# A change to a kernel

A Trainium2 kernel in raw Bass. Each change is traced through the code before it is run; then its result is given, and at the end why.

## The inputs

From the reference program:

~~~python
D_MODEL = 1024
BATCH = 1
SEQ = 512
DEPTH = 1
MIX_WIDTH = D_MODEL
ATT_WIDTH = MIX_WIDTH // 2
GMLP_WIDTH = MIX_WIDTH - ATT_WIDTH
ATT_HEAD_DIM = 64
N_ATT_HEADS = ATT_WIDTH // ATT_HEAD_DIM
N_GMLP_GROUPS = 8
GMLP_GROUP_DIM = GMLP_WIDTH // N_GMLP_GROUPS
CHUNK = 128
Q_BLOCK = 128
D_FF = 2816
CONV_WIDTH = 3
EPS = 1e-6
Q_END = ATT_WIDTH
K_END = 2 * ATT_WIDTH
V_END = 3 * ATT_WIDTH
U_END = V_END + GMLP_WIDTH
G_END = U_END + GMLP_WIDTH
IN_COLS = G_END + N_ATT_HEADS
CHUNK_2 = 64
LEFT_CHUNKS = 8
BAND = (LEFT_CHUNKS + 1) * CHUNK_2
MLA_HEADS = 8
MLA_Q_RANK = 256
MLA_KV_RANK = 128
MLA_NOPE = 64
MLA_ROPE = 32
MLA_QK = MLA_NOPE + MLA_ROPE
MLA_V = 64
ROPE_THETA = 10000.0
CA_HEADS = 8
CA_HEAD_DIM = 64
REL_CLIP = 128
D_MIX = MLA_HEADS * MLA_V + CA_HEADS * CA_HEAD_DIM
D_IN = MLA_Q_RANK + MLA_KV_RANK + MLA_ROPE + 3 * CA_HEADS * CA_HEAD_DIM
N_MOD = 6
NEG_INF = -1e30
_drawn_inputs = setup_inputs
def setup_inputs(seed=0):
    out = dict(first_inputs(seed))
    for name, value in second_inputs(seed + 1).items():
        if name != "x":
            out[name + "_2"] = value
    return out
def setup_inputs(seed=0):
    import zlib
    import numpy as np
    out = dict(_drawn_inputs(seed))
    spreads = {}
    factors = {'norm_mix_g': 3.442,
     'gmlp_norm_g': 8.0,
     'norm_ffn_g': 4.451,
     'conv_b': 8.0,
     'g_attn_norm_2': 6.946,
     'g_q_latent_2': 8.0,
     'g_kv_latent_2': 5.34,
     'g_mla_q_2': 8.0,
     'g_mla_k_2': 8.0,
     'g_ca_q_2': 8.0,
     'g_ca_k_2': 8.0,
     'conv_b_2': 17.98,
     'g_mlp_norm_2': 6.337}
    for name, (base, spread) in spreads.items():
        noise = np.random.default_rng([zlib.crc32(name.encode()), seed]).standard_normal(out[name].shape)
        drawn = base * np.exp(spread * noise) if base else spread * noise
        out[name] = __import__('jax').numpy.asarray(drawn.astype(out[name].dtype))
    for name, factor in factors.items():
        out[name] = (out[name] * factor).astype(out[name].dtype)
    return out
~~~

## The kernel

This version passes the check below. Parts that the changes do not touch are left out, as marked.

~~~python
from contextlib import ExitStack
import numpy as np
import concourse.bass as bass
from concourse import mybir
ALU = mybir.AluOpType
ACT = mybir.ActivationFunctionType
F32 = mybir.dt.float32
F32R = mybir.dt.float32r
BF16 = mybir.dt.bfloat16
I32 = mybir.dt.int32
AX_X = mybir.AxisListType.X
P = 128
D = 1024
T = 512
KD = D // P
TB = T // P
HEADS = 8
HD = 64
PAIRS = HEADS // 2
# ... lines 20 to 36 left out
H = T // 2
ROW_PAD = 248
SMALL_PAD = 128
STREAM1 = [("ua", 1), ("vg", 2), ("ub", 1), ("f", 1), ("v", 2), ("qk", PAIRS), ("out", KD // 2), ("up", KF)]
STREAM2 = [("kvr", 1), ("ql", 1), ("cqk", PAIRS), ("cv", 2), ("mq", 1), ("mkv", 1), ("out", KD // 2), ("up", KF)]
# ... lines 42 to 67 left out
def build(nc, xT, cols_in, stream1, down1, stream2, down2, ada, c_row, w_spatial_T, b_spatial_rows, positions, rel_rows, outT):
    ctx = ExitStack()
    with ctx:
        def sem(name):
            return ctx.enter_context(nc.semaphore(name))
        def sb(name, shape, dt=F32, scope=ctx):
            return scope.enter_context(nc.sbuf_tensor(name, shape, dt))
# ... lines 75 to 98 left out
        scratch = [sb(f"scratch{s}", [P, T]) for s in range(4)]
        ss_acc = sb("ss_acc", [P, T])
        ss_final = sb("ss_final", [P, T])
        trig_room = ada_raw[:, :, :].rearrange("p k c -> p (k c)")
        q_trig, k_trig, ang, turn = [trig_room[:, T * b:T * b + T] for b in range(4)]
        pos_i = turn.bitcast(I32)
        def col(name, j=0):
            return cols[:, bass.ds(COLS[name][0] + j, 1)]
        def col_at(name, a, b):
            c = COLS[name][0]
            return cols[a:b, c:c + 1]
        with ExitStack() as s:
            acth = sb("acth", [P, KF, T], F32R, s)
            actl = sb("actl", [P, KF, T], F32R, s)
        with ExitStack() as s:
            v1 = sb("v1", [P, TB, 512], F32, s)
            u_sb = sb("u_sb", [P, 4, T], F32, s)
            q1 = sb("q1", [P, PAIRS, T], F32, s)
            k1 = sb("k1", [P, PAIRS, T], F32, s)
            dec_q = sb("dec_q", [P, T], F32R, s)
# ... lines 119 to 125 stand in the diff
            wsT = sb("wsT", [P, HEADS, P], F32, s)
            bsp = sb("bsp", [P, 4, P], F32, s)
            vsum = sb("vsum", [P, TB * HEADS], F32, s)
            vrs = sb("vrs", [P, TB * HEADS], F32, s)
            neg_max1 = sb("neg_max1", [P, 32], F32, s)
            row_sum1 = sb("row_sum1", [P, 32], F32, s)
            ident1 = sb("ident1", [P, P], F32, s)
            ident_b1 = sb("ident_b1", [P, P], BF16, s)
            causal_b = sb("causal_b", [P, P], BF16, s)
            sb("to_row1", [P, SMALL_PAD], F32, s)
            with ExitStack() as s2:
                vg = sb("vg", [P, TB, 512], F32, s2)
            with ExitStack() as s2:
                ol = sb("ol", [P, PAIRS, T], F32R, s2)
        with ExitStack() as s:
            qlh = sb("qlh", [P, 2, T], F32R, s)
            qll = sb("qll", [P, 2, T], F32R, s)
            kvh = sb("kvh", [P, T], F32R, s)
# ... lines 144 to 150 stand in the diff
            ident2 = sb("ident2", [P, P], F32, s)
            ident_b2 = sb("ident_b2", [P, P], BF16, s)
            flip = sb("flip", [P, P], F32, s)
            flip_r = sb("flip_r", [P, P], F32R, s)
            ones96 = sb("ones96", [P, P], F32, s)
            ones64 = sb("ones64", [P, P], F32, s)
            chunk_b = sb("chunk_b", [P, P], BF16, s)
            sb("to_row2", [P, SMALL_PAD], F32, s)
            sq2 = [sb(f"sq2{b}", [P, T], F32, s) for b in range(2)]
            sqk = [sb(f"sqk{b}", [P, T], F32, s) for b in range(2)]
            with ExitStack() as s2:
                cq = sb("cq", [P, PAIRS, T], F32, s2)
                ck = sb("ck", [P, PAIRS, T], F32, s2)
                rel = [sb(f"rel{b}", [P, T], F32, s2) for b in range(2)]
                rel_h = [sb(f"rel_h{b}", [P, T], F32R, s2) for b in range(4)]
                rel_l = [sb(f"rel_l{b}", [P, T], F32R, s2) for b in range(4)]
            with ExitStack() as s2:
                mq = sb("mq", [P, HEADS, T], F32, s2)
                mk = sb("mk", [P, HEADS, T], F32, s2)
        landed = [sem(f"landed{s}") for s in range(2)]
# ... lines 171 to 213 left out
        mixing.mm, mixing.bias, mixing.done = sems("mixing", "mm", "bias", "done")
        att = Stage()
        att.qk, att.max, att.exp, att.rinv, att.norm, att.pt, att.ptc, att.pv = sems("att", "qk", "max", "exp", "rinv", "norm", "pt", "ptc", "pv")
# ... lines 217 to 227 left out
        lat = Stage()
        lat.hi, lat.lo = sems("lat", "hi", "lo")
        P1 = {"u": [1, 2, 8, 9], "vg0": 3, "vg": [4, 5, 6, 7], "f": 10, "v0": 11, "v": [12, 13, 14, 15],
              "q": [16, 18, 20, 22], "k": [17, 19, 21, 23]}
        P2 = {"kv": 1, "rope": 2, "ql": [3, 4], "q": [5, 7, 9, 11], "k": [6, 8, 10, 12], "v0": 13, "v": [14, 15, 16, 17],
              "mq": [18 + 2 * x for x in range(HEADS)], "mk": [19 + 2 * x for x in range(HEADS)], "mv": [34, 35, 36, 37]}
        V2_BANKS = bank[4:6] + bank[0:2]
        MV_BANKS = bank[4:6] + bank[2:4]
        JOB_KV, JOB_QL = 0, 1
        def job_c(p, which):
            return 2 + 2 * p + which
        def job_m(hd, which):
            return 2 + 2 * PAIRS + 2 * hd + which
        N_SQ = {}
        for x in range(2 + 2 * PAIRS + 2 * HEADS):
            N_SQ[x] = x + 1 + (x >= JOB_QL)
        def c_bank(p):
            return (6, 4, 0)[p % 3]
        def m_bank(hd):
# ... lines 247 to 254 stand in the diff
        MIX_BANKS = [bank[4], bank[7], bank[5], bank[6]]
        FIRST_OUT = bank[2:4]
        OUT_BANKS = bank[3:7]
        PIECES = [(KD - 2, 0, OUT_BANKS[2]), (KD - 1, 0, OUT_BANKS[3]), (KD - 2, 1, OUT_BANKS[0]), (KD - 1, 1, OUT_BANKS[1])]
        WHOLE = KD - 2
        DOWN_PIECES = [bank[5], bank[7]]
        def unit(a, step):
            return a * STEPS + step
        def width(step):
            return P * (step % TB + 1)
        def scores_banks(a, V):
            if a == 0:
                return [bank[(2 * V + e) % 3] for e in range(2)]
            return [bank[b] for b in ((2, 3), (0, 1))[V % 2]]
        def head_tiles(a, p):
            if a == 0:
                return oh[:, p, :], ol[:, p, :]
            k = (None, 4, 0)[a] + p
            return xh[:, k, :], xl[:, k, :]
# ... lines 274 to 329 left out
        def _(pool):
# ... lines 331 to 366 left out
            def constant(ins):
                nonlocal made
                made += 1
                ins.then_inc(setup2, 1)
# ... lines 371 to 389 left out
            def rel_parts(hd):
                source, high, low = rel[hd % 2], rel_h[hd % 4], rel_l[hd % 4]
                pool.wait_ge(rel_landed[hd % 2], 32 * (hd // 2 + 1))
                if hd >= 4:
                    pool.wait_ge(att.qk, 2 * unit(1, TB * (hd // 2 - 1)))
# ... lines 395 to 406 left out
        def _(act):
# ... lines 408 to 419 left out
            def split_quarter(n, x, used, value):
# ... lines 421 to 424 left out
                ins = act.activation(wh[m % 2][:, w * x:w * x + w], raw[m % 2][:, w * x:w * x + w], ACT.Copy)
                if x == 3:
                    ins.then_inc(hi_done, 1)
# ... lines 428 to 433 left out
            def rsqrt(out, mean_of, width, eps, done, count, times=1):
                act.activation(out, mean_of, ACT.Ln, bias=eps[:, :], scale=float(times * times) / width).then_inc(done, 1)
                act.wait_ge(done, count + 1)
                act.activation(out, out, ACT.Exp, scale=-0.5).then_inc(done, 1)
# ... lines 438 to 440 left out
            def norm_high(norm, eps, shift=None, aside=()):
                for x in range(2 * KD):
# ... lines 443 to 445 left out
                    if x == KD - 1:
                        norm_rsqrt(norm, 1, eps)
                    act.wait_ge(norm.tmp, x + 1)
                    if shift is None:
                        act.activation(xh[:, k, half(j)], norm_tile(x), ACT.Copy).then_inc(norm.hi, 1)
                    else:
                        act.activation(xh[:, k, half(j)], norm_tile(x), ACT.Identity, bias=mod[:, shift, k:k + 1]).then_inc(norm.hi, 1)
            def heads_high(a, p):
                act.wait_ge(att.pv, unit(a, TB * (p + 1)))
                act.activation(head_tiles(a, p)[0], HEADS_BANKS[p % 2][:, :], ACT.Copy).then_inc(heads.hi, 1)
            def attend(a, prob, probT, neg_max, row_sum, col0, beside=None):
                for step in range(STEPS + LAG):
                    if beside is not None:
                        beside(step)
                    if TURN_LAG <= step < STEPS + TURN_LAG:
                        V, w = unit(a, step - TURN_LAG), width(step - TURN_LAG)
                        act.wait_ge(att.pt, V + 1)
                        if V >= 2:
                            act.wait_ge(att.pv, V - 1)
# ... lines 465 to 476 stand in the diff
                heads_high(a, PAIRS - 1)
            def piece(res, norm, x):
                m, j, _ = PIECES[x]
                square(norm, m, res.h, WHOLE + x + 1, WHOLE + x + 1, half(j))
            def residual_out(res, norm, base):
                for c in range(KD // 2):
                    if c < KD // 2 - 1:
                        for m in (2 * c, 2 * c + 1):
                            square(norm, m, res.h, m + 1, m + 1)
                        split_next(base + c, res.mm, 2 * c + 2)
                piece(res, norm, 0)
                piece(res, norm, 1)
                norm_rsqrt(norm, 0, eps_c)
                piece(res, norm, 2)
            def after_out(res, norm, base):
                return {3: lambda: piece(res, norm, 3)} | quarters(base + KD // 2 - 1, res.mm, WHOLE + len(PIECES))
            def residual_down(res, norm, base, aside=None):
                def tile(m, base, i=None):
                    for e in range(2):
# ... lines 496 to 506 left out
            def up(L, base):
                act.preload_act_table(ACT.Silu)
                with act.Fori(0, KF // 2) as i:
                    def start(r):
                        act.wait_ge(L.mm, i * 4 + (r + 1))
                        act.activation(scratch[r][:, :], bank[r][:, :], ACT.Identity, bias=col(L.b, i * 4 + r),
# ... lines 513 to 543 left out
            act.activation(csil[:, :], c_raw, ACT.Exp, scale=-1.0).then_inc(csil_done, 1)
            act.wait_ge(csil_done, 1)
            act.activation(csil[:, :], csil[:, :], ACT.Ln, bias=ones[:, 0:1]).then_inc(csil_done, 1)
            act.wait_ge(csil_done, 2)
            act.activation(csil[:, :], csil[:, :], ACT.Exp, scale=-1.0).then_inc(csil_done, 1)
# ... lines 549 to 566 left out
            act.activation(lf[0][:, :], bank[4][:, :], ACT.Abs, bias=col("b_forget")).then_inc(forget.act, 1)
            act.wait_ge(forget.act, 1)
            act.activation(lf[0][:, :], lf[0][:, :], ACT.Exp, scale=-1.0).then_inc(forget.act, 1)
            act.wait_ge(forget.act, 2)
            act.activation(lf[0][:, :], lf[0][:, :], ACT.Ln, bias=ones[:, 0:1]).then_inc(forget.act, 1)
# ... lines 572 to 580 left out
            def beside(step):
                p, x = step // TB + 1, step % TB
                if p < PAIRS and x == 1:
                    queries(p)
                if p < PAIRS and x == 3:
                    split_next(7 + p, p1.mm, P1["k"][p])
                t = step - (STEPS - TB - 1)
                if 0 <= t < 4:
                    act.wait_ge(p1.mm, P1["k"][PAIRS - 1])
                    act.wait_ge(mixing.done, t + 1)
                    act.activation(xh[:, 4 + t, :], scratch[t][:, :], ACT.Copy).then_inc(mix.hi, 1)
            attend(0, prob1, probT1, neg_max1, row_sum1, 0, beside)
# ... lines 593 to 595 left out
            def sines():
# ... lines 597 to 599 left out
                act.activation(q_trig[64:96, :], turn[64:96, :], ACT.Sin, bias=halfpi_c[64:96, :], scale=-1.0).then_inc(trig.act, 1)
                act.activation(k_trig[0:64, :], turn[0:64, :], ACT.Sin, bias=halfpi_c[0:64, :], scale=-1.0).then_inc(trig.act, 1)
# ... lines 602 to 627 left out
            def head_root(job, width, ss_bank, times=1):
# ... lines 629 to 632 left out
                act.activation(r[:, :], ss_bank[:, :], ACT.Ln, bias=(eps_c if times == 1 else eps64_c)[:, :],
                               scale=float(times * times) / width).then_inc(head.root, 1)
                act.wait_ge(head.root, job + 1)
                act.activation(r[:, :], r[:, :], ACT.Exp, scale=-0.5).then_inc(head.rstd, 1)
# ... lines 637 to 652 left out
            for p in range(PAIRS + 1):
                if p < PAIRS:
# ... lines 655 to 674 left out
            attend(1, prob2, probT2, neg_max2, row_sum2, 0, next_chunk)
# ... lines 676 to 691 left out
            attend(2, prob2, probT2, neg_max2, row_sum2, 2 * STEPS, next_chunks)
# ... lines 693 to 697 left out
        def _(dve):
            def ada_sum(a):
                dve.wait_ge(ada_landed, a * 16 + 16)
                if isinstance(a, int) and a < ADA_EARLY:
                    dve.tensor_tensor(ada_raw[:, :, :], ada_raw[:, :, :],
                                      csil[:, :].rearrange("p (e k) -> p e k", e=1).broadcast_to([P, ADA_TILES, D]),
                                      ALU.mult).then_inc(ada_scaled, 1)
                    dve.wait_ge(ada_scaled, a + 1)
                else:
                    dve.wait_ge(csil_moved, 2)
                    for e, c in enumerate(CSIL_HALVES):
                        part = ada_raw[:, :, T * e:T * e + T]
                        dve.tensor_tensor(part, part, c[:, :].rearrange("p (e k) -> p e k", e=1).broadcast_to([P, ADA_TILES, T]),
                                          ALU.mult).then_inc(ada_scaled, 1)
# ... lines 712 to 719 left out
            def norm_tiles(norm, scale, shift=None, aside=None):
                for x in range(2 * KD + 1):
                    if x == 3 and aside is not None:
                        aside()
                    if x < 2 * KD:
# ... lines 725 to 729 left out
                        dve.scalar_tensor_tensor(norm_tile(x), h[:, k, half(j)], scale(k), scratch[1][:, half(j)], ALU.mult, ALU.mult).then_inc(norm.tmp, 1)
# ... lines 731 to 738 left out
            def add_residual(res, m, b, value, gain, tokens=slice(0, T)):
# ... lines 740 to 742 left out
                else:
                    dve.scalar_tensor_tensor(h[:, m, tokens], b[:, tokens], mod[:, gain, bass.ds(m, 1)], h[:, m, tokens], ALU.mult, ALU.add).then_inc(res.h, 1)
# ... lines 745 to 764 left out
            def add_weighted(n, m, norm, tokens=slice(0, T)):
                dve.wait_ge(weighted_acc, n + 1)
                dve.wait_ge(norm.sq, n + 1)
                dve.scalar_tensor_tensor(ss_acc[:, tokens], scratch[0][:, tokens], final_w[:, bass.ds(m, 1)], ss_acc[:, tokens],
                                         ALU.mult, ALU.add).then_inc(weighted_acc, 1)
# ... lines 770 to 787 left out
            def up(L, ada_too):
                def four_tiles(i, ada_chunks):
                    def conv(r):
                        for tap in (1, 0):
# ... lines 792 to 796 left out
                            dve.scalar_tensor_tensor(scratch[r][:, d:T], bank[r][:, 0:T - d], col(L.w, i * 12 + (3 * r + tap)),
                                                     scratch[r][:, d:T], ALU.mult, ALU.add).then_inc(L.tap if tap else L.conv, 1)
                    def gated(r):
                        dve.wait_ge(L.conv, i * 4 + (r + 1))
                        dve.wait_ge(L.silu, i * 2 + (r - 1))
                        dve.tensor_tensor(scratch[r][:, :], scratch[r][:, :], scratch[r - 2][:, :], ALU.mult).then_inc(L.gated, 1)
                    def low(r):
                        dve.wait_ge(L.hi, i * 2 + (r - 1))
                        dve.tensor_tensor(actl[:, i * 2 + (r - 2), :], scratch[r][:, :], acth[:, i * 2 + (r - 2), :].bitcast(F32), ALU.subtract).then_inc(L.lo, 1)
                    if ada_chunks > 0:
                        ada_sum(i * 2 + 3)
                    conv(0)
                    conv(1)
                    if ada_chunks > 1:
                        ada_sum(i * 2 + 4)
                    conv(2)
                    gated(2)
                    conv(3)
                    gated(3)
                    low(2)
                    low(3)
                with dve.Fori(0, KF // 2 - 1) as i:
                    four_tiles(i, 2 if ada_too else 0)
                four_tiles(KF // 2 - 1, 1 if ada_too else 0)
            def heads_low(a, p):
                high, low = head_tiles(a, p)
# ... lines 823 to 829 stand in the diff
                        V, w, c = unit(a, step), width(step), col0 + 2 * step
                        if a == 0:
                            for e in range(2):
                                dve.wait_ge(att.qk, 2 * V + e + 1)
                                dve.tensor_reduce(neg_max[:, c + e:c + e + 1], scores_banks(a, V)[e][:, 0:w], AX_X, ALU.max, negate=True).then_inc(att.max, 1)
                        else:
                            b = (2, 0)[V % 2]
                            dve.wait_ge(att.qk, 2 * V + 2)
# ... lines 838 to 851 stand in the diff
            def mix_low(e0, count, tile0, source):
                for e in range(count):
                    dve.wait_ge(mix.hi, e0 + e + 1)
                    dve.tensor_tensor(xl[:, tile0 + e, :], source(e)[:, :], xh[:, tile0 + e, :].bitcast(F32), ALU.subtract).then_inc(mix.lo, 1)
            zero(norm_mix, ss_acc)
            def input_sums(j):
                for n in range(KD * j, KD * j + KD):
                    dve.wait_ge(norm_mix.acc, n + 1)
                    dve.wait_ge(norm_mix.sq, n + 1)
                    dve.tensor_tensor(ss_acc[:, half(j)], ss_acc[:, half(j)], sq_room(n), ALU.add).then_inc(norm_mix.acc, 1)
            input_sums(0)
            dve.wait_ge(cols_landed, 16)
            norm_tiles(norm_mix, lambda k: col("mix_g", k), None, lambda: input_sums(1))
            dve.wait_ge(csil_done, 3)
            dve.tensor_tensor(csil[:, :], csil[:, :], c_raw, ALU.mult).then_inc(csil_done, 1)
            dve.wait_ge(csil_done, 4)
            ada_sum(0)
            for t in range(TB):
                dve.wait_ge(p1.act, 3 + t)
                dve.tensor_tensor(scratch[2 + t % 2][:, :], vg[:, t, :], vg[:, t, :], ALU.mult).then_inc(gate.sq, 1)
# ... lines 872 to 881 left out
            dve.tensor_tensor_scan(dec_all[:, :], scratch[0][:, :], lf[1][:, :], 0.0, ALU.mult, ALU.add).then_inc(forget.dve, 1)
# ... lines 883 to 885 left out
            dve.tensor_scalar(dec_all[0:32, :], dec_q[0:32, :].bitcast(F32), -1.0, None, ALU.mult).then_inc(decay.dve, 1)
            dve.tensor_scalar(dec_all[32:64, :], lf[0][32:64, :], -1.0, None, ALU.mult).then_inc(decay.dve, 1)
# ... lines 888 to 890 left out
            dve.tensor_scalar(dec_q[0:64, :], dec_all[0:64, :], 0.0, 1.0, ALU.mult, ALU.add).then_inc(decay.dve, 1)
            dve.wait_ge(decay.dve, 6)
            dve.wait_ge(gate.rstd, 2)
            for t in range(TB):
                groups = vg[:, t, :].rearrange("p (g d) -> p g d", g=HEADS)
                dve.tensor_tensor(groups, groups,
                                  vrs[:, HEADS * t:HEADS * t + HEADS].rearrange("p (g c) -> p g c", c=1).broadcast_to([P, HEADS, HD]),
                                  ALU.mult).then_inc(gate.done, 1)
# ... lines 899 to 902 left out
            for t in range(4):
                dve.wait_ge(mixing.mm, t + 1)
                dve.scalar_tensor_tensor(scratch[t][:, :].rearrange("p (n i) -> p n i", n=TB), MIX_BANKS[t][:, :].rearrange("p (n i) -> p n i", n=TB),
                                         col("gmlp_g", t), bsp[:, t:t + 1, :].broadcast_to([P, TB, P]), ALU.mult, ALU.add).then_inc(mixing.bias, 1)
                dve.wait_ge(mixing.bias, t + 1)
                dve.tensor_tensor(scratch[t][:, :], scratch[t][:, :], u_sb[:, t, :], ALU.mult).then_inc(mixing.done, 1)
# ... lines 909 to 912 left out
            def decay_head(hd):
                if hd < HEADS:
                    dve.tensor_scalar(dec_k[hd % 4][:, :], dec_all[:, :], col("head_row", hd), None, ALU.mult).then_inc(decay.head, 1)
            decay_head(0)
            decay_head(1)
            def next_keys(step):
                p = step // TB + 1
                if p < PAIRS and step % TB == 3:
                    keys(p)
            def beside(step):
                if step % TB < 2:
                    decay_head(2 * (step // TB) + 2 + step % TB)
                t = step - (STEPS - TB)
                if 0 <= t < 4:
                    mix_low(t, 1, 4 + t, lambda e: scratch[t])
            attend(0, prob1, neg_max1, row_sum1, 0, next_keys, beside)
# ... lines 929 to 936 left out
            for j, g in enumerate(("attn2_g", "mlp2_g")):
                a = COLS[g][0]
                dve.scalar_tensor_tensor(modA[:, j, :], mod[:, 3 * j + 1, :], 1.0, cols[:, a:a + KD], ALU.add, ALU.mult).then_inc(mod_done, 1)
            a = COLS["final_g"][0]
            gains = cols[:, a:a + KD]
            dve.tensor_tensor(final_w[:, :], gains, gains, ALU.mult).then_inc(mod_done, 1)
            dve.wait_ge(mod_done, 4)
            dve.tensor_scalar(final_w[:, :], final_w[:, :], EPS, None, ALU.add).then_inc(mod_done, 1)
            dve.tensor_tensor(modA[:, 0, :], modA[:, 0, :], gains, ALU.mult).then_inc(mod_done, 1)
# ... lines 946 to 950 left out
            steps = [
                lambda: dve.tensor_copy(ang, pos_i),
                lambda: dve.tensor_scalar(ang, ang, col("inv_freq"), None, ALU.mult),
                lambda: dve.tensor_scalar(turn, ang, float(0.5 / np.pi), TURNS, ALU.mult, ALU.add),
                lambda: dve.tensor_scalar(turn, turn, -TURNS, None, ALU.add),
                lambda: dve.scalar_tensor_tensor(ang, turn, -C1, ang, ALU.mult, ALU.add),
                lambda: dve.scalar_tensor_tensor(ang, turn, -C2, ang, ALU.mult, ALU.add),
                lambda: dve.scalar_tensor_tensor(ang, turn, -C3, ang, ALU.mult, ALU.add),
# ... lines 959 to 964 left out
            def trig_rows():
                dve.wait_ge(trig.act, 5)
                dve.wait_ge(trig.dve, 9)
                dve.tensor_scalar(q_trig, q_trig, col("mq_g"), col("q_sign"), ALU.mult, ALU.mult).then_inc(trig.row, 1)
                dve.tensor_scalar(k_trig, k_trig, col("mkr_g"), col("k_sign"), ALU.mult, ALU.mult).then_inc(trig.row, 1)
# ... lines 970 to 973 left out
            dve.tensor_tensor(k_rope[64:P, :], bank[1][64:P, :], k_trig[64:P, :], ALU.mult).then_inc(rope.dve, 1)
            dve.tensor_tensor(turn[64:P, :], bank[1][0:64, :], k_trig[0:64, :], ALU.mult).then_inc(rope.dve, 1)
# ... lines 976 to 981 left out
            dve.scalar_tensor_tensor(r[:, :], bank[0][:, :], col("kvl_g"), r[:, :], ALU.mult, ALU.mult).then_inc(head.pre, 1)
            r = head_rstd(JOB_QL)
            for t in range(2):
                dve.scalar_tensor_tensor(scratch[2 + t][:, :], bank[2 + t][:, :], col("ql_g", t), r[:, :], ALU.mult, ALU.mult).then_inc(head.pre, 1)
# ... lines 986 to 991 left out
            for k in range(KD):
                dve.scalar_tensor_tensor(h[:, k, :], h[:, k, :], col("final_g", k), ss_acc[:, :], ALU.mult, ALU.mult).then_inc(norm_final.tmp, 1)
            for p in range(PAIRS):
                for which, (out, g) in enumerate(((cq, "cq_g"), (ck, "ck_g"))):
                    r = head_rstd(job_c(p, which))
                    dve.scalar_tensor_tensor(out[:, p, :], bank[c_bank(p) + which][:, :], col(g), r[:, :], ALU.mult, ALU.mult).then_inc(head.done, 1)
# ... lines 998 to 1000 left out
            attend(1, prob2, neg_max2, row_sum2, 0)
# ... lines 1002 to 1004 left out
            for hd in range(HEADS):
# ... lines 1006 to 1010 left out
                dve.tensor_tensor(mq[:, hd, :], tile[:, :], q_trig, ALU.mult).then_inc(head.pre, 1)
                dve.wait_ge(head.pre, 4 + 2 * hd)
                dve.tensor_tensor(mq[:, hd, :], mq[:, hd, :], r[:, :], ALU.mult).then_inc(head.done, 1)
                tile = bank[m_bank(hd) + 1]
                r = head_rstd(job_m(hd, 1))
                dve.scalar_tensor_tensor(mk[0:64, hd, :], tile[0:64, :], col_at("mk_g", 0, 64), r[0:64, :], ALU.mult, ALU.mult).then_inc(head.pre, 1)
                dve.tensor_tensor(mk[64:P, hd, :], k_rope[64:P, :], r[64:P, :], ALU.mult).then_inc(head.done, 1)
            attend(2, prob2, neg_max2, row_sum2, 2 * STEPS)
# ... lines 1019 to 1024 left out
        def _(pe):
            def split_product(out, lhs, rhs, first, last):
                for n, (a, b) in enumerate(((0, 0), (0, 1), (1, 0))):
                    ins = pe.matmul(out, lhs[a], rhs[b], start=first and n == 0, stop=last and n == 2)
                return ins
# ... lines 1030 to 1033 left out
            def features_tile(out, slot, e, tokens=slice(0, T), inputs=inputs):
                for k in range(KD):
                    a = PAIR_COLS * k + P * e
                    ins = split_product(out[:, tokens], weights(slot, a, a + P), inputs(k, tokens.start, tokens.stop), k == 0, k == KD - 1)
                return ins
            def normed_pair(banks, slot, mm, norm, aside):
                for j in range(2):
                    for k in range(KD):
# ... lines 1042 to 1044 left out
                        for e in range(2):
                            a = PAIR_COLS * k + P * e
                            ins = split_product(banks[e][:, half(j)], weights(slot, a, a + P), inputs(k, H * j, H * j + H), k == 0, k == KD - 1)
                            if j == 1 and k == KD - 1:
                                ins.then_inc(mm, 1)
            def tokens_tiles(banks, order, slots, n0, mm, ready=None):
                for c in range(2):
                    pe.wait_ge(lo_done, n0 + c + 1)
                    for t in order:
                        if c == 0 and ready is not None:
                            ready(t)
                        for kk in range(4):
                            k = 4 * c + kk
                            ins = split_product(banks[t][:, :], inputs(k, P * t, P * t + P), weights(slots[c], 512 * kk, 512 * kk + 512),
                                                k == 0, k == KD - 1)
                        if c == 1 or t == order[-1]:
                            ins.then_inc(mm, 1)
            def norm_sum(norm, j, acc, count):
                pe.wait_ge(acc, count)
                pe.matmul(SS_BANKS[j][:, half(j)], ones[:, :], ss_acc[:, half(j)], start=True, stop=True).then_inc(norm.ss, 1)
            def attend(a, ready, scores, bias, v, prob, probT, ident, beside=None):
                for step in range(STEPS + LAG):
                    if step < STEPS:
# ... lines 1068 to 1078 stand in the diff
                    if beside is not None:
                        beside(step)
                    if TURN_LAG <= step < STEPS + TURN_LAG:
                        V, i = unit(a, step - TURN_LAG), (step - TURN_LAG) % TB
                        pe.wait_ge(att.norm, 2 * V + 2)
                        if V >= 1:
# ... lines 1085 to 1091 stand in the diff
                        pe.wait_ge(att.ptc, V + 1)
                        if p >= 2 and i == 0:
                            pe.wait_ge(heads.lo, PAIRS * a + p - 1)
                        for j in range(i + 1):
                            for e in range(2):
                                r, c = HD * e, HD * (2 * p + e)
                                ins = pe.matmul(HEADS_BANKS[p % 2][r:r + HD, P * i:P * i + P], v[:, j, c:c + HD],
                                                probT[V % 2][:, e, P * j:P * j + P], start=j == 0, stop=j == i)
                        ins.then_inc(att.pv, 1)
            def mixed(a, k, t0=0, t1=T):
                if k >= PAIRS:
                    return inputs(k, t0, t1)
                high, low = head_tiles(a, k)
                return high[:, t0:t1], low[:, t0:t1]
            def first_out(base, a, k):
                for e in range(2):
                    c = PAIR_COLS * k + P * e
                    ins = split_product(FIRST_OUT[e][:, :], weights(base % 2, c, c + P), mixed(a, k), k == PAIRS, k == PAIRS - 1)
                return ins
            def out_begins(base, a, step):
                if step < STEPS:
                    return
                if step == STEPS:
                    pe.wait_ge(lo_done, base + 1)
                    if a == 0:
                        pe.wait_ge(mix.lo, 4)
# ... lines 1118 to 1125 stand in the diff
                    ins = first_out(base, a, k)
                    if k == PAIRS - 1:
                        ins.then_inc(res.mm, 2)
                def inputs(k, t0, t1):
                    return mixed(a, k, t0, t1)
                for m in range(2, WHOLE):
                    n = base + m // 2
                    if m % 2 == 0:
                        pe.wait_ge(lo_done, n + 1)
                    if m >= 4:
                        pe.wait_ge(res.h, m - 2)
                    features_tile(OUT_BANKS[m % 4], n % 2, m % 2, inputs=inputs).then_inc(res.mm, 1)
                n = base + WHOLE // 2
                pe.wait_ge(lo_done, n + 1)
                for x, (m, j, b) in enumerate(PIECES):
                    pe.wait_ge(res.h, WHOLE - 3 + x)
                    if x == 3:
                        norm_sum(norm, 0, norm.acc, WHOLE + 3)
                    features_tile(b, n % 2, m % 2, half(j), inputs).then_inc(res.mm, 1)
            def residual_down(L, res, base, norm):
                def two_tiles(i, first=False):
                    m0, c0 = (0, base) if first else (2, base + 4)
                    for r in range(2):
                        for e in range(2):
# ... lines 1150 to 1153 left out
                            for kk in range(KF // 2):
# ... lines 1155 to 1157 left out
                                ins = split_product(bank[4 + r][:, :], weights(slot, P * kk, P * kk + P), (acth[:, k, :], actl[:, k, :]),
                                                    k == 0, k == KF - 1)
                            ins.then_inc(res.mm, 1)
# ... lines 1161 to 1168 left out
                for m, j, e in ((KD - 2, None, 0), (KD - 2, None, 1), (KD - 1, 1, 0), (KD - 1, 0, 0), (KD - 1, 0, 1), (KD - 1, 1, 1)):
# ... lines 1170 to 1176 left out
                    for kk in range(KF // 2):
# ... lines 1178 to 1180 left out
                        ins = split_product(out[:, tokens], weights(n % 2, P * kk, P * kk + P), (acth[:, k, tokens], actl[:, k, tokens]),
                                            k == 0, k == KF - 1)
                    if (j, e) != (1, 0):
                        ins.then_inc(res.mm, 1)
# ... lines 1185 to 1227 left out
            for t in range(4):
                for c in range(TB):
                    for g in (2 * t, 2 * t + 1):
                        a = HD * (g % 2)
                        ins = pe.matmul(MIX_BANKS[t][a:a + HD, P * c:P * c + P], vg[:, c, HD * g:HD * g + HD], wsT[:, g, :], start=True, stop=True)
                ins.then_inc(mixing.mm, 1)
# ... lines 1234 to 1238 left out
            def next_pair(quarter):
                p, e, k0 = quarter // 4 + 1, quarter % 4 // 2, 4 * (quarter % 2)
                if p >= PAIRS:
# ... lines 1242 to 1246 left out
                elif k0 == 0:
                    pe.wait_ge(p1.act, 9 + p)
                for k in range(k0, k0 + 4):
                    a = PAIR_COLS * k + P * e
                    ins = split_product(NEXT_BANK[:, :], weights(n % 2, a, a + P), inputs(k), k == 0, k == KD - 1)
                    if k == KD - 1:
                        ins.then_inc(p1.mm, 1)
# ... lines 1254 to 1273 left out
            attend(0, forgetting_ready, forgetting, decays, v1, prob1, probT1, ident1, beside)
# ... lines 1275 to 1278 left out
            def head_sum(job, out, ones_of, squares):
                pe.wait_ge(head.sq, N_SQ[job])
                for n, sq in enumerate(squares):
                    ins = pe.matmul(out[:, :], ones_of[:, :], sq[:, :], start=n == 0, stop=n == len(squares) - 1)
                ins.then_inc(head.ss, 1)
# ... lines 1284 to 1300 left out
            for p in range(PAIRS):
                n = BASE2["cqk"] + p
                pe.wait_ge(lo_done, n + 1)
                for which in range(2):
                    if p == 0 and which == 0:
                        pe.wait_ge(norm_final.rstd, 1)
                    elif p == 1:
                        pe.wait_ge(head.root, which + 1)
                    elif p == 2:
                        pe.wait_ge(lat.lo, 3)
                        pe.wait_ge(rope.dve, 2)
                    elif p == 3:
# ... lines 1313 to 1319 left out
            def pairs_taken(t):
                if t == 2:
                    pair_sums(PAIRS - 1)
# ... lines 1323 to 1325 left out
            def chunked_ready(step):
                if step == 0:
                    pe.wait_ge(head.root, job_c(PAIRS - 1, 1) + 1)
                if step == 1:
                    pe.wait_ge(head.done, 2 * PAIRS)
                    pe.wait_ge(p2.dve, TB)
            def chunked(p, i, e, out, w):
                pe.matmul(out[:, 0:w], cq[rows(e), p, P * i:P * i + P], ck[rows(e), p, 0:w], start=True, stop=False)
            def relative(p, i, e, out, w):
                hd = 2 * p + e
                if i == 0:
                    pe.wait_ge(rel_low, hd + 1)
                pe.matmul(out[:, 0:w], flip_r[:, :], rel_h[hd % 4][:, T - w:T], start=False, stop=False)
                return pe.matmul(out[:, 0:w], flip_r[:, :], rel_l[hd % 4][:, T - w:T], start=False, stop=True)
            nq, nk = BASE2["mq"], BASE2["mkv"]
            def mla_head(hd):
                if hd == 0:
                    pe.wait_ge(lo_done, nk + 1)
                    pe.wait_ge(att.exp, 2 * unit(1, STEPS - 1))
                if hd == 1:
                    pe.wait_ge(att.exp, 2 * unit(1, STEPS))
                if hd >= 3:
                    pe.wait_ge(head.done, 2 * PAIRS + 2 * (hd - 2))
                for k in range(2):
                    a = 1024 * k + P * hd
                    ins = split_product(bank[m_bank(hd)][:, :], weights(nq % 2, a, a + P), (qlh[:, k, :], qll[:, k, :]), k == 0, k == 1)
# ... lines 1352 to 1359 stand in the diff
                split_product(MV_BANKS[t][:, :], (kvh[:, P * t:P * t + P], kvl[:, P * t:P * t + P]), weights(nk % 2, 1024, 1536),
                              True, True).then_inc(p2.mm, 1)
            for hd in range(1, HEADS + 1):
                if 2 <= hd < HEADS:
                    mla_head(hd)
                if hd == HEADS:
                    mla_values(0)
                    mla_values(1)
                for which in range(2):
                    x = job_m(hd - 1, which)
                    if hd == 1:
                        pe.wait_ge(heads.lo, 2 * PAIRS)
                    if hd >= 2:
                        pe.wait_ge(head.root, x - 1)
                    head_sum(x, bank[6 + which], ones96, [(sq2, sqk)[which][(hd - 1) % 2]])
            mla_values(2)
            mla_values(3)
            def latent_ready(step):
                if step == 0:
                    pe.wait_ge(p2.dve, 2 * TB)
                if step == 1:
                    pe.wait_ge(head.done, 2 * PAIRS + 2 * HEADS)
# ... lines 1382 to 1387 left out
            attend(2, latent_ready, latent, chunk_mask, v2, prob2, probT2, ident2, lambda step: out_begins(BASE2["out"], 2, step))
# ... lines 1389 to 1406 left out
def kernel(**inputs):
    import concourse.bacc as bacc
# ... lines 1409 to 1415 left out
    qk = np.concatenate([np.concatenate([w[:, P * p:P * p + P], w[:, 512 + P * p:512 + P * p + P]], 1) for p in range(PAIRS)], 1)
# ... lines 1417 to 1423 left out
    cqk = np.concatenate([np.concatenate([ca[:, P * p:P * p + P], ca[:, 512 + P * p:512 + P * p + P]], 1) for p in range(PAIRS)], 1)
# ... lines 1425 to 1461 left out
    half = ROPE // 2
    inv = np.power(f32(ROPE_THETA), -np.arange(half, dtype=f32) / f32(half)).astype(f32)
    features("inv_freq", np.tile(inv, P // half))
    sign = np.concatenate([-np.ones(half, f32), np.ones(half, f32)])
    scale = f32(MLA_QK ** -0.5)
    features("q_sign", np.concatenate([np.ones(96, f32), sign]) * scale)
    features("k_sign", np.concatenate([np.ones(64, f32), sign, sign]))
    packed = np.concatenate([parts[name].astype(f32) for name in COLS], 1)
    distance = np.clip(T - 1 - np.arange(REL_LEN), -REL_CLIP, REL_CLIP)
    arrays = {
        "xT": f["x"][0].T,
        "cols_in": packed,
        "stream1": stream1,
        "down1": down_chunks(f["w_down"][0]),
        "stream2": stream2,
        "down2": down_chunks(f["w_down_2"][0]),
        "ada": f["w_ada_2"][0].T.reshape(N_ADA, ADA_TILES, P, D).transpose(0, 2, 1, 3).reshape(N_ADA * P, ADA_TILES * D),
        "c_row": f["c_2"].reshape(1, D),
        "w_spatial_T": f["w_spatial"][0].transpose(2, 0, 1).reshape(P, HEADS * P),
        "b_spatial_rows": np.repeat(f["b_spatial"][0].reshape(4, 2, 1, P), HD, axis=2).transpose(1, 2, 0, 3).reshape(P, 4 * P),
# ... lines 1482 to 1488 stand in the diff
        args[name] = nc.dram_tensor(name, a.shape, mybir.dt.from_np(a.dtype), kind="ExternalInput").ap()
    outT = nc.dram_tensor("outT", (D, T), F32, kind="ExternalOutput").ap()
    build(nc, **args, outT=outT)
    r = run_bass_kernel_spmd(nc, [arrays], core_ids=[0])
    return np.ascontiguousarray(r.results[0]["outT"].T).reshape(1, T, D)
~~~

## The check

Each version is built for the chip and then run in the instruction-level simulator with its race detector on. The run must end, and the outputs must be finite and agree with the reference within bounds. A version can fail by a data race, a semaphore race, a deadlock, NaN or inf, wrong values, a read of memory that it has not written, or a refusal by the build. The simulator fills memory that was never written with NaN and refuses most reads of bytes that still belong to an earlier tile.

## Change 1, to the kernel above

~~~diff
--- before.py
+++ after.py
@@ -119,7 +119,7 @@
             dec_all = sb("dec_all", [P, T], F32, s)
             dec_k = [sb(f"dec_k{b}", [P, T], F32R, s) for b in range(4)]
             lf = [sb(f"lf{b}", [P, T], F32, s) for b in range(2)]
-            prob1 = [sb(f"prob1{b}", [P, 2, T], F32, s) for b in range(3)]
+            prob1 = [sb(f"prob1{b}", [P, 2, T], F32, s) for b in range(4)]
             probT1 = [sb(f"probT1{b}", [P, 2, T], F32, s) for b in range(2)]
             oh = sb("oh", [P, PAIRS, T], F32R, s)
             csil = sb("csil", [P, D], F32, s)
@@ -144,7 +144,7 @@
             kvl = sb("kvl", [P, T], F32R, s)
             k_rope = sb("k_rope", [P, T], F32, s)
             v2 = sb("v2", [P, TB, 512], F32, s)
-            prob2 = [sb(f"prob2{b}", [P, 2, T], F32, s) for b in range(3)]
+            prob2 = [sb(f"prob2{b}", [P, 2, T], F32, s) for b in range(4)]
             probT2 = [sb(f"probT2{b}", [P, 2, T], F32, s) for b in range(2)]
             neg_max2 = sb("neg_max2", [P, 64], F32, s)
             row_sum2 = sb("row_sum2", [P, 64], F32, s)
@@ -247,8 +247,8 @@
             return (2, 0, 4)[hd % 3]
         STEPS = PAIRS * TB
         NORM_LAG = 1
-        TURN_LAG = 2
-        LAG = 3
+        TURN_LAG = 3
+        LAG = 4
         NEXT_BANK = bank[3]
         TURN_BANKS = psum[:, 4:6, :]
         HEADS_BANKS = bank[6:8]
@@ -465,12 +465,12 @@
                         act.activation(probT[V % 2][:, :, 0:w], TURN_BANKS[:, :, 0:w], ACT.Copy).then_inc(att.ptc, 1)
                     if step < STEPS:
                         V, w = unit(a, step), width(step)
-                        if V >= 3:
-                            act.wait_ge(att.pt, V - 2)
+                        if V >= 4:
+                            act.wait_ge(att.pt, V - 3)
                         for e in range(2):
                             c = col0 + 2 * step + e
                             act.wait_ge(att.max, 2 * V + e + 1)
-                            act.activation(prob[V % 3][:, e, 0:w], scores_banks(a, V)[e][:, 0:w], ACT.Exp, bias=neg_max[:, c:c + 1],
+                            act.activation(prob[V % 4][:, e, 0:w], scores_banks(a, V)[e][:, 0:w], ACT.Exp, bias=neg_max[:, c:c + 1],
                                            scale=1.0, accum_out=row_sum[:, c:c + 1]).then_inc(att.exp, 1)
                     if step > TB + LAG - 1 and (step - LAG) % TB == 0:
                         heads_high(a, (step - LAG) // TB - 1)
@@ -823,7 +823,7 @@
                 dve.wait_ge(heads.hi, PAIRS * a + p + 1)
                 dve.tensor_tensor(low, HEADS_BANKS[p % 2][:, :], high.bitcast(F32), ALU.subtract).then_inc(heads.lo, 1)
             def attend(a, prob, neg_max, row_sum, col0, before=None, beside=None):
-                for step in range(STEPS + NORM_LAG):
+                for step in range(STEPS + LAG):
                     if step < STEPS:
                         if before is not None:
                             before(step)
@@ -838,14 +838,14 @@
                             dve.tensor_reduce(neg_max[:, c:c + 2], psum[:, b:b + 2, 0:w], AX_X, ALU.max, negate=True).then_inc(att.max, 2)
                         if beside is not None:
                             beside(step)
-                    if step >= NORM_LAG:
+                    if NORM_LAG <= step < STEPS + NORM_LAG:
                         v = step - NORM_LAG
                         V, w, c = unit(a, v), width(v), col0 + 2 * v
                         dve.wait_ge(att.exp, 2 * V + 2)
                         dve.reciprocal(row_sum[:, c:c + 2], row_sum[:, c:c + 2]).then_inc(att.rinv, 1)
                         dve.wait_ge(att.rinv, V + 1)
-                        dve.tensor_scalar(prob[V % 3][:, 0, 0:w], prob[V % 3][:, 0, 0:w], row_sum[:, c:c + 1], None, ALU.mult).then_inc(att.norm, 1)
-                        dve.tensor_scalar(prob[V % 3][:, 1, 0:w], prob[V % 3][:, 1, 0:w], row_sum[:, c + 1:c + 2], None, ALU.mult).then_inc(att.norm, 1)
+                        dve.tensor_scalar(prob[V % 4][:, 0, 0:w], prob[V % 4][:, 0, 0:w], row_sum[:, c:c + 1], None, ALU.mult).then_inc(att.norm, 1)
+                        dve.tensor_scalar(prob[V % 4][:, 1, 0:w], prob[V % 4][:, 1, 0:w], row_sum[:, c + 1:c + 2], None, ALU.mult).then_inc(att.norm, 1)
                     if step > TB + LAG and (step - LAG - 1) % TB == 0:
                         heads_low(a, (step - LAG - 1) // TB - 1)
                 heads_low(a, PAIRS - 1)
@@ -1068,11 +1068,11 @@
                         V, p, i, w = unit(a, step), step // TB, step % TB, width(step)
                         outs = scores_banks(a, V)
                         ready(step)
+                        if a == 0 and step:
+                            pe.wait_ge(att.exp, 2 * V - 1)
+                        elif step >= 2:
+                            pe.wait_ge(att.exp, 2 * V - 2)
                         for e in range(2):
-                            if a == 0 and 2 * V + e >= 3:
-                                pe.wait_ge(att.exp, 2 * V + e - 2)
-                            elif a > 0 and step >= 2:
-                                pe.wait_ge(att.exp, 2 * V - 2)
                             scores(p, i, e, outs[e], w)
                         for e in range(2):
                             bias(p, i, e, outs[e], w).then_inc(att.qk, 1)
@@ -1085,7 +1085,7 @@
                             pe.wait_ge(att.ptc, V)
                         for e in range(2):
                             for j in range(i + 1):
-                                ins = pe.transpose(TURN_BANKS[:, e, P * j:P * j + P], prob[V % 3][:, e, P * j:P * j + P], ident[:, :])
+                                ins = pe.transpose(TURN_BANKS[:, e, P * j:P * j + P], prob[V % 4][:, e, P * j:P * j + P], ident[:, :])
                         ins.then_inc(att.pt, 1)
                     if step >= LAG:
                         V, p, i = unit(a, step - LAG), (step - LAG) // TB, (step - LAG) % TB
@@ -1118,8 +1118,7 @@
                     else:
                         pe.wait_ge(heads.lo, PAIRS * a)
                     pe.wait_ge(att.exp, 2 * unit(a, STEPS - 1))
-                for k in ((4, 5), (6,), (7,))[step - STEPS]:
-                    first_out(base, a, k)
+                first_out(base, a, PAIRS + step - STEPS)
             def residual_out(res, norm, base, a):
                 for k in range(PAIRS):
                     pe.wait_ge(heads.lo, PAIRS * a + k + 1)
@@ -1352,8 +1351,8 @@
                 ins.then_inc(p2.mm, 1)
                 split_product(bank[m_bank(hd) + 1][:, :], weights(nk % 2, P * hd, P * hd + P), (kvh[:, :], kvl[:, :]), True, True).then_inc(p2.mm, 1)
             def first_heads(step):
-                if step in (STEPS, STEPS + 1):
-                    mla_head(step - STEPS)
+                if step in (STEPS + 1, STEPS + 2):
+                    mla_head(step - STEPS - 1)
             attend(1, chunked_ready, chunked, relative, v2, prob2, probT2, ident2, first_heads)
             def mla_values(t):
                 pe.wait_ge(head.done, 2 * PAIRS + 2 * (6 + t // 2))
@@ -1482,7 +1481,7 @@
         "positions": f["positions_2"].reshape(1, T).astype(np.int32),
         "rel_rows": f["rel_bias_2"][0][:, distance + REL_CLIP],
     }
-    nc = bacc.Bacc("TRN2", target_bir_lowering=False, num_devices=1, dynamic_dma_scratch_size=4096)
+    nc = bacc.Bacc("TRN2", target_bir_lowering=False, num_devices=1, dynamic_dma_scratch_size=2048)
     args = {}
     for name, a in arrays.items():
         a = arrays[name] = np.ascontiguousarray(a)
~~~

### Trace

1. The diff, in order.
 - `prob1`, `prob2`: 3 to 4 buffers of [P, 2, 512] F32, 4096 bytes per partition more in each of two scopes.
 - `TURN_LAG` 2 to 3 and `LAG` 3 to 4: PE, ACT and DVE loops, banks 4 to 7.
 - ACT `attend`: `V >= 4`, `att.pt` wait `V - 3`, `prob[V % 4]`.
 - DVE `attend`: range `STEPS + LAG`, a bounded normalise guard, `prob[V % 4]`.
 - PE `attend`: the `att.exp` waits move out of the `e` loop; transposes read `prob[V % 4]`.
 - `out_begins`: one `first_out` per step.
 - `first_heads`: steps 17 and 18 instead of 16 and 17.
 - `dynamic_dma_scratch_size` 4096 to 2048.

2. Does each index of `prob` agree, and is reuse guarded? The ACT writer, DVE normaliser and PE transpose all use V % 4. The Exp of unit V reuses unit V-4's buffer and runs `act.wait_ge(att.pt, V - 3)`. One `att.pt` per unit means V-3 counts units 0 to V-4. At V=4 the wait is 1 (unit 0); V=5 waits 2; V=20 waits 17 (unit 16); V=47 waits 44 (unit 43). Unit V-4's in-place normalise precedes its transpose through `att.norm, 2 * V + 2`. At V=16 the buffer is `prob2` and the wait of 13 is merely conservative. Closed by the pt wait.

3. PE score waits for a=0. The banks are `(2 * V + e) % 3`. Score n = 2V+e reuses score n-3's bank, so exp count n-2 is needed: 2V-2 for e=0 and 2V-1 for e=1. The merged wait is 2V-1.
 - V=1: wait 1. Score 2 takes fresh bank 2, score 3 reuses bank 0 of score 0.
 - V=2: wait 3. Scores 4 and 5 reuse banks 1 and 2 of scores 1 and 2.
 - V=15: wait 29, covering scores 27 and 28.
 Each Exp waits for `att.max`, so the DVE reader of the bank is finished too. For a>0 the wait 2V-2 covers unit V-2, whose bank pair is reused, and a=0 step 0 falls through an `elif` that is false. The old e=1 wait already preceded both `att.qk` increments, because the bias loop follows both scores; raising e=0's wait to it withholds no signal. Covered.

4. Can the deeper pipeline lock? PE step s does scores s, `beside`, transpose s-3, product s-4. ACT step s copies turn s-3, then does Exp s. DVE step s does maxima s, then normalise s-1.
 - s=3: PE scores for a=0 need exp 5, made at ACT step 2, before any turn copy. Transpose 0 needs norm 2 (DVE step 1).
 - s=4: PE needs exp 7 from ACT step 3, which first copies unit 0 after PE step 3's transpose. Product 0 needs ptc 1, the same copy.
 - s=10: scores need exp 19 (ACT step 9); that step needs pt 7 from PE step 9 and pv 5, made at PE step 8.
 - s=19: no scores or transpose of a new score; transposes end at step 18 (unit 15), copied at ACT step 18; product 15 runs at PE step 19.
 Every dependence points to an earlier step or earlier in the same one. There is no cycle among the printed waits.

5. Does the DVE extension leave anything twice or undone? The normalise guard `NORM_LAG <= step < STEPS + NORM_LAG` gives steps 1 to 16, units 0 to 15. ACT `heads_high` fires at steps 8, 12, 16 for p=0, 1, 2, then p=3 after the loop. DVE `heads_low` fires at 9, 13, 17 for p=0, 1, 2, then p=3 at the end. Step 17 needs a range past 17, and the new range is 20. The PE waits at product p=2 (step 12) for `heads.lo` 1 and at p=3 (step 16) for 2, produced at DVE steps 9 and 13. ACT step 16 waits for pv of unit 11, made at PE step 15. All four pairs come out once.

6. Are banks 4 to 7 safe at the new steps? A transpose is guarded by `pe.wait_ge(att.ptc, V)` before overwriting the previous turn. The ACT copy into `probT[V % 2]` waits pv V-1, which covers unit V-2. HEADS banks are reused for p=2 only after `heads.lo` of p=0. At the chunked attention, `chunked_ready` waits `head.done` 8 at step 1, well before the first product at step 4. The latent one has its `p2.dve` and `head.done` waits at steps 0 and 1. No bank guard depended on the old lag.

7. `out_begins` previously issued (4, 5), (6), (7) at steps 16, 17, 18. Now the k values are 4, 5, 6, 7 at steps 16 to 19, each once. `start` is k == 4; k = 0 to 3 follow in `residual_out`, with stop at 3. For a=0, banks 2 and 3 are entered after exp 30: bank 2's last score is number 29, and unit 15 uses banks 0 and 1. For a=2 the wait is 94, ending unit 46 on banks 2 and 3, while unit 47 uses 0 and 1. `mix.lo` 4 is made by DVE step 15 from ACT step 14. An open group gets no second `start` in its banks. Sound.

8. `first_heads`: `mla_head(0)` at step 17 writes banks 2 and 3 after exp 62 (unit 30), and `mla_head(1)` at step 18 writes banks 0 and 1 after exp 64 (unit 31). LAG 4 gives steps up to 19, so both still run. `mla_head(2)` on banks 4 and 5 follows `attend`, where PE waited for the last `att.ptc`. Could ACT's `next_chunk` wait for these heads while PE needs ACT? Its body is left out; the printed head only needs `lo_done` and exps. The callbacks now receive step 19 as well. The printed `beside` on ACT does nothing there (p = 5, t = 8), and DVE's is inside `step < STEPS`.

9. Does growth disturb overlaid scopes? Each prob buffer is a multiple of 512 bytes, so later alignments stay. In the first mixer `csil` moves from 76 to 80 KiB of its scope to 80 to 84 KiB; `actl` spans 44 to 88 KiB, so it overlapped before and still does, at later tiles (18 and 19 instead of 16 and 17). DVE uses `CSIL_HALVES` after `csil_moved` 2; the copy itself is left out. `ident2` moves from about 42.5 KiB (in `acth`) to 46.5 KiB (in `actl`); both arrays are read by the same down products. Whoever orders the second block's constants behind those products is left out, but no printed line distinguishes the arrays' lifetimes there.

10. Space: the mixer-1 scope, about 96 KiB, becomes about 100 KiB, which exceeds the 88 KiB of `acth` and `actl` and the roughly 94 KiB of the third scope, so the peak grows 4096 bytes. The scratch setting returns 2048 if it counts bytes per partition. The total cannot be formed, since lines 75 to 98 are left out. The Trainium skill's page on debugging hangs names too many descriptors for the Pool carveout as a hang cause; whether Pool issues any DMAs that would use it is not in the printed lines, so this remains open.

11. Weighing: the pipeline changes agree on every engine. The riskiest access is ACT's Exp into `prob[V % 4]`, closed by `act.wait_ge(att.pt, V - 3)`. Remaining doubt is the space total and the smaller scratch (H first), then unseen callbacks (D). The forecast is a pass.

Verdict before the run: it passes the check (chance of passing: 80 in 100).

### Result

The version passed the check. It also gave the right result on a Trainium2 chip.

## Why change 1 passed

A near version read memory that it had not written, or went out of bounds:

~~~text
RuntimeError: Attempt to read data for sbuf tensor ol (id: 66) accessed memory that's potentially conflicting with
  - vg (line 74, 
~~~

From that version to this one:

~~~diff
--- before.py
+++ after.py
@@ -824,5 +824,5 @@
                 dve.tensor_tensor(low, HEADS_BANKS[p % 2][:, :], high.bitcast(F32), ALU.subtract).then_inc(heads.lo, 1)
             def attend(a, prob, neg_max, row_sum, col0, before=None, beside=None):
-                for step in range(STEPS + NORM_LAG):
+                for step in range(STEPS + LAG):
                     if step < STEPS:
                         if before is not None:
@@ -839,5 +839,5 @@
                         if beside is not None:
                             beside(step)
-                    if step >= NORM_LAG:
+                    if NORM_LAG <= step < STEPS + NORM_LAG:
                         v = step - NORM_LAG
                         V, w, c = unit(a, v), width(v), col0 + 2 * v
~~~

The easiest place to break was the Vector loop that writes the low halves of the heads. `heads_low` fires when `step > TB + LAG and (step - LAG - 1) % TB == 0`. With `LAG = 3` that means steps 8, 12 and 16. With `LAG = 4` it means 9, 13 and 17. Pair 2 is therefore written at step 17.

The near version kept `range(STEPS + NORM_LAG)`, whose last step is 16. It skipped `heads_low(a, 2)`, then ran `heads_low(a, PAIRS - 1)` after the loop as the third `heads.lo` increment. In the first mixer, PE's `pe.wait_ge(heads.lo, PAIRS * a + k + 1)` for k = 2 asks for 3. Pair 3's increment meets that, so PE goes on to read `ol[:, 2, :]`, which nobody wrote. `vg` and `ol` stand in sibling scopes, so those bytes were still `vg`'s. The message names `ol` and `vg`; that the slice was pair 2 is likely, being read from the code. The lacking fourth increment would also leave k = 3 waiting (not run).

Here `range(STEPS + LAG)` runs to step 19, and `if NORM_LAG <= step < STEPS + NORM_LAG:` keeps the normaliser to units 0 to 15. The rule comes from the code and the message: a step at which work fires must lie inside the loop.

The trace in hindsight. The forecast was right. Step 5 decided it: it listed steps 9, 13 and 17 for `heads_low`, saw that "Step 17 needs a range past 17", and checked the normaliser's bound. Step 11 named the Exp into `prob[V % 4]` as the riskiest access; that line is sound, but the near version broke at step 5's place instead.

The result settles step 10's doubt for this run: the 4096 bytes of growth fit and the smaller scratch caused no failure, on the simulator or the chip. It also settles step 8's unseen `next_chunk` callback and step 9's ordering of the overlaid constants; steps 8, 9 and 10 rested in part on left-out lines.

To carry over. When a pipeline lag grows, recompute the last step at which each engine's delayed work fires and check that it is inside that engine's loop range. Also check that a counting semaphore cannot be met by a later item's increment in place of a skipped one.
